# A change to a kernel

A Trainium2 kernel in Tile for eight cores. Each change is traced through the code before it is run; then its result is given, and at the end why.

## The inputs

From the reference program:

~~~python
D_MODEL = 1024
BATCH = 1
SEQ = 256
DEPTH = 2
N_META = 16
BLOCK_Q = 128
HEAD_DIM = 128
FOX_HEADS = 4
SB_HEADS = 4
FOX_WIDTH = FOX_HEADS * HEAD_DIM
SB_WIDTH = SB_HEADS * HEAD_DIM
LRU_WIDTH = 512
LRU_BLOCKS = 8
LRU_BLOCK_DIM = LRU_WIDTH // LRU_BLOCKS
LRU_C = 8.0
CONV_WIDTH = 4
N_BRANCH = 3
D_FF = 2816
N_EXPERTS = 8
TOP_K = 2
D_FF_EXPERT = 3584
N_DENSE = (DEPTH + 1) // 2
N_MOE = DEPTH // 2
RMS_EPS = 1e-6
NEG = -1e30
SPLIT_SIZES = (3 * FOX_WIDTH, FOX_HEADS, 3 * SB_WIDTH, LRU_WIDTH, LRU_WIDTH, N_BRANCH * D_MODEL)
IN_COLS = 3 * FOX_WIDTH + FOX_HEADS + 3 * SB_WIDTH + 2 * LRU_WIDTH + N_BRANCH * D_MODEL
kernel_name = 'hybrid_fox_stickbreak_rglru_moe'
_drawn_inputs = setup_float32
def setup_float32(seed: int = 0) -> dict:
    key = jax.random.key(0)
    ks = iter(jax.random.split(key, 40))
    f32 = jnp.float32
    def nrm(shape, scale):
        return jax.random.normal(next(ks), shape, f32) * scale
    u = jax.random.uniform(next(ks), (DEPTH, LRU_WIDTH), f32, 0.9, 0.999)
    a_base = u ** (1.0 / LRU_C)
    lru_lambda = jnp.log(a_base) - jnp.log1p(-a_base)
    return {
        'x': nrm((BATCH, SEQ, D_MODEL), 1.0),
        'meta_tokens': nrm((N_META, D_MODEL), 1.0),
        'g_mix': 1.0 + nrm((DEPTH, D_MODEL), 0.02),
        'w_in': nrm((DEPTH, D_MODEL, IN_COLS), D_MODEL ** -0.5),
        'b_forget': 3.0 + nrm((DEPTH, FOX_HEADS), 0.5),
        'b_gate': nrm((DEPTH, N_BRANCH * D_MODEL), 0.02),
        'conv_w': nrm((DEPTH, CONV_WIDTH, LRU_WIDTH), CONV_WIDTH ** -0.5),
        'conv_b': nrm((DEPTH, LRU_WIDTH), 0.02),
        'lru_wa': nrm((DEPTH, LRU_BLOCKS, LRU_BLOCK_DIM, LRU_BLOCK_DIM), LRU_BLOCK_DIM ** -0.5),
        'lru_ba': nrm((DEPTH, LRU_WIDTH), 0.02),
        'lru_wx': nrm((DEPTH, LRU_BLOCKS, LRU_BLOCK_DIM, LRU_BLOCK_DIM), LRU_BLOCK_DIM ** -0.5),
        'lru_bx': nrm((DEPTH, LRU_WIDTH), 0.02),
        'lru_lambda': lru_lambda,
        'w_fox_o': nrm((DEPTH, FOX_WIDTH, D_MODEL), FOX_WIDTH ** -0.5),
        'w_sb_o': nrm((DEPTH, SB_WIDTH, D_MODEL), SB_WIDTH ** -0.5),
        'w_lru_o': nrm((DEPTH, LRU_WIDTH, D_MODEL), LRU_WIDTH ** -0.5),
        'w_out': nrm((DEPTH, D_MODEL, D_MODEL), D_MODEL ** -0.5),
        'g_ffn': 1.0 + nrm((DEPTH, D_MODEL), 0.02),
        'ffn_w_gate': nrm((N_DENSE, D_MODEL, D_FF), D_MODEL ** -0.5),
        'ffn_w_up': nrm((N_DENSE, D_MODEL, D_FF), D_MODEL ** -0.5),
        'ffn_w_down': nrm((N_DENSE, D_FF, D_MODEL), D_FF ** -0.5),
        'router_w': nrm((N_MOE, D_MODEL, N_EXPERTS), D_MODEL ** -0.5),
        'moe_w_gate': nrm((N_MOE, N_EXPERTS, D_MODEL, D_FF_EXPERT), D_MODEL ** -0.5),
        'moe_w_up': nrm((N_MOE, N_EXPERTS, D_MODEL, D_FF_EXPERT), D_MODEL ** -0.5),
        'moe_w_down': nrm((N_MOE, N_EXPERTS, D_FF_EXPERT, D_MODEL), D_FF_EXPERT ** -0.5),
        'g_final': 1.0 + nrm((D_MODEL,), 0.02),
    }
def setup_float32(seed=0):
    import zlib
    import numpy as np
    out = dict(_drawn_inputs(seed))
    spreads = {}
    factors = {'b_gate': 2.87, 'lru_ba': 12.923, 'lru_bx': 7.556, 'g_final': 7.935}
    for name, (base, spread) in spreads.items():
        noise = np.random.default_rng([zlib.crc32(name.encode()), seed]).standard_normal(out[name].shape)
        drawn = base * np.exp(spread * noise) if base else spread * noise
        out[name] = __import__('jax').numpy.asarray(drawn.astype(out[name].dtype))
    for name, factor in factors.items():
        out[name] = (out[name] * factor).astype(out[name].dtype)
    return out
def setup_inputs():
    return {k: jnp.asarray(v).astype(jnp.bfloat16) for k, v in setup_float32(0).items()}
~~~

## The kernel

This version passes the check below.

~~~python
import numpy as np
import concourse.bass as bass
from concourse import mybir
from contextlib import ExitStack
BF = mybir.dt.bfloat16
HF = mybir.dt.float16
F32 = mybir.dt.float32
U32 = mybir.dt.uint32
I32 = mybir.dt.int32
A = mybir.AluOpType
AF = mybir.ActivationFunctionType
AX = mybir.AxisListType
ALL = ("core_a", "core_b", "hbm")
L = 272
NEG = -1e30
EPS = 1e-6
CAP = 96
SCALE = 128 ** -0.5
GELU_C = 0.7978845608028654
LNEXP_SET = 6
SILU_SET = 18
CH = ((0, 128), (1, 128), (2, 16))
def input_shard_spec():
    return {
        "x": (None, None, ALL),
        "meta_tokens": (None, ALL),
        "g_mix": (None, ALL),
        "conv_w": (None, None, ALL),
        "conv_b": (None, ALL),
        "lru_wa": (None, ALL, None, None),
        "lru_ba": (None, ALL),
        "lru_wx": (None, ALL, None, None),
        "lru_bx": (None, ALL),
        "lru_lambda": (None, ALL),
        "w_fox_o": (None, None, ALL),
        "w_sb_o": (None, None, ALL),
        "w_lru_o": (None, None, ALL),
        "w_out": (None, None, ALL),
        "ffn_w_gate": (None, None, ALL),
        "ffn_w_up": (None, None, ALL),
        "ffn_w_down": (None, ALL, None),
        "router_w": (None, ALL, None),
        "moe_w_gate": (None, ALL, None, None),
        "moe_w_up": (None, ALL, None, None),
        "moe_w_down": (None, ALL, None, None),
    }
def kernel(tc, ins, outs):
    nc = tc.nc
    V, S, T, P, D = nc.vector, nc.scalar, nc.tensor, nc.gpsimd, nc.sync
    mm = T.matmul
    E = mybir.EngineType
    pid = nc.partition_id()
    hbase = D.snap(pid * 128 + (pid // 4) * 1028)
    percore = np.zeros((8, 128, 8), np.float32)
    for c in range(8):
        percore[c, :, 0] = c < 4
        percore[c, :, 1] = c >= 4
        percore[c, :, 2] = c
        percore[c, :, 3] = 128 * c + np.arange(128)
        percore[c, :, 4] = NEG if c >= 4 else 0.0
        percore[c, :, 5] = -1.0 if c < 4 else 0.0
        percore[c, :, 6] = -1.0 if c >= 4 else 0.0
    percore_t = nc.inline_tensor(percore, name="percore_tab")
    def load_table(i):
        S.add_instruction(mybir.InstLoadActFuncSet(
            name=nc.get_next_instruction_name(), engine=E.Activation, ins=[], outs=[], act_func_set_id=i))
    es = ExitStack()
    with es:
        es.enter_context(nc.allow_non_contiguous_dma(reason="small parameter loads"))
        wp = es.enter_context(tc.tile_pool(name="wp", bufs=1))
        cp = es.enter_context(tc.tile_pool(name="cp", bufs=1))
        bp = es.enter_context(tc.tile_pool(name="bp", bufs=1))
        ps = es.enter_context(tc.tile_pool(name="ps", bufs=1, space=bass.MemoryType.PSUM))
        es.enter_context(tc.manual_schedule(engines={E.PE, E.Activation, E.DVE, E.Pool, E.SP}))
        def psa(shape=(128, 512), dt=F32):
            return ps.tile(list(shape), dt, name="psa", tag="a", bufs=4)
        def psb(shape=(128, 512), dt=F32):
            return ps.tile(list(shape), dt, name="psb", tag="b", bufs=2)
        def psc(shape=(128, 512), dt=F32):
            return ps.tile(list(shape), dt, name="psc", tag="c", bufs=2)
        def warm(us):
            t = psb()
            for _ in range(round(us / 0.213)):
                mm(t[:, 0:256], onesb[:], onesb[:].unsqueeze(1).to_broadcast([128, 2, 128]), start=True, stop=True)
        def wslot(tag):
            return wp.tile([128, 12288], BF, name="w" + tag, tag=tag)
        stream = []
        def push(cost, fn):
            stream.append((cost, fn))
        def release(us, after=None):
            first = True
            while stream and us > 0:
                cost, fn = stream.pop(0)
                us -= cost
                d = fn()
                if first and after is not None:
                    tc.add_manual_dep(
                        d.ins, after.ins.name,
                        mybir.DependencyInfo(mybir.DependencyClass.Sync, mybir.DependencyReason.DATA),
                        reason="weight stream pacing")
                first = False
        HG = bp.tile([128, 8, L], HF, name="HG")
        RW = bp.tile([8, 384], HF, name="RW")
        OB = bp.tile([128, 8, L], HF, name="OB")
        LB = bp.tile([128, 4, L], HF, name="LB")
        MB = bp.tile([128, 8, L], HF, name="MB")
        HT = HG[:, :, 0:256].rearrange("p r (t f) -> p r t f", t=2)
        ST = bp.tile([128, 8, 18], F32, name="STB")
        slotD = wp.tile([128, 12288], BF, name="wD", tag="D")
        FR = slotD[:, 0:8 * L].bitcast(HF).rearrange("p (r t) -> p r t", r=8)
        xt = cp.tile([128, 3, 128], BF, name="xt")
        x = ins["x"]
        D.dma_start(out=xt[16:128, 0, :], in_=x[0, 0:112, :])
        S.dma_start(out=xt[0:16, 0, :], in_=ins["meta_tokens"][:, :])
        D.dma_start(out=xt[:, 1, :], in_=x[0, 112:240, :])
        S.dma_start(out=xt[0:16, 2, :], in_=x[0, 240:256, :])
        pc = cp.tile([128, 8], F32, name="pc")
        gm = cp.tile([128, 2], BF, name="gm")
        S.dma_start(out=gm[:], in_=ins["g_mix"].rearrange("l p -> p l"))
        cwb = cp.tile([64, 2, 4], BF, name="cwb")
        pb = cp.tile([128, 3, 2], BF, name="pb")
        wab = cp.tile([64, 2, 2, 64], BF, name="wab")
        rows = cp.tile([8, 128], BF, name="rows")
        bfb = cp.tile([128, 2], BF, name="bfb")
        isF, isS, pidc, rowc, negS, mF, mS = (pc[:, i:i + 1] for i in range(7))
        def load_mix(l, tag):
            w = wslot(tag)
            wi = ins["w_in"]
            def part(cost, off, n, dst, c0=0):
                push(cost, lambda: D.dma_start(
                    out=dst[:, :, c0:c0 + n],
                    in_=wi[l, :, bass.ds(off, n)].rearrange("(k p) c -> p k c", p=128)))
            r = {}
            r["q"] = w[:, 0:1024].rearrange("p (k c) -> p k c", k=8)
            r["k"] = w[:, 1024:2048].rearrange("p (k c) -> p k c", k=8)
            r["v"] = w[:, 10248:11288].rearrange("p (k c) -> p k c", k=8)
            r["l"] = w[:, 3072:4096].rearrange("p (k c) -> p k c", k=8)
            r["g"] = [w[:, 4096 + 1024 * b:5120 + 1024 * b].rearrange("p (k c) -> p k c", k=8) for b in range(3)]
            r["fo"] = w[:, 7168:7680].rearrange("p (k c) -> p k c", k=4)
            r["so"] = w[:, 7680:8192].rearrange("p (k c) -> p k c", k=4)
            r["wo"] = w[:, 8192:9216].rearrange("p (k c) -> p k c", k=8)
            r["lo"] = w[:, 9216:9728].rearrange("p (k c) -> p k c", k=4)
            part(1.46, hbase + 1024, 128, r["v"])
            part(0.45, pid % 4 + 1536, 1, r["v"], 128)
            part(1.46, hbase, 128, r["q"])
            if l == 0:
                part(1.46, hbase + 512, 128, r["k"])
            part(0.73, pid * 64 + 3076, 64, r["l"])
            part(0.73, pid * 64 + 3588, 64, r["l"], 64)
            if l == 1:
                part(1.46, hbase + 512, 128, r["k"])
            for b in range(3):
                part(1.46, pid * 128 + (4100 + 1024 * b), 128, r["g"][b])
            push(0.4, lambda: D.dma_start(out=r["lo"], in_=ins["w_lru_o"][l].rearrange("(p k) c -> p k c", p=128)))
            push(0.73, lambda: D.dma_start(out=r["fo"], in_=ins["w_fox_o"][l].rearrange("(k p) c -> p k c", p=128)))
            push(0.73, lambda: D.dma_start(out=r["so"], in_=ins["w_sb_o"][l].rearrange("(k p) c -> p k c", p=128)))
            if l == 1:
                push(0.8, lambda: D.dma_start(out=r["wo"], in_=ins["w_out"][l].rearrange("(p k) c -> p k c", p=128)))
            return r
        def push_down(r, j):
            for a in range(4):
                push(0.79, lambda a=a: D.dma_start(
                    out=r[2][:, a, :], in_=ins["moe_w_down"][0, 0, 512 * j + 128 * a:512 * j + 128 * a + 128, :]))
        def load_moe(j, tag, down=True):
            w = wslot(tag)
            r = (
                w[:, 0:4096].rearrange("p (k c) -> p k c", k=8),
                w[:, 4096:8192].rearrange("p (k c) -> p k c", k=8),
                w[:, 8192:12288].rearrange("p (a c) -> p a c", a=4),
            )
            for i, n in ((0, "moe_w_gate"), (1, "moe_w_up")):
                for h in range(4):
                    push(0.79, lambda i=i, n=n, h=h: D.dma_start(
                        out=r[i][:, 2 * h:2 * h + 2, :],
                        in_=ins[n][0, 0, 256 * h:256 * h + 256, 512 * j:512 * j + 512].rearrange("(k p) c -> p k c", p=128)))
            if down:
                push_down(r, j)
            return r
        W = {0: load_mix(0, "A")}
        wB = wslot("B")
        fg = wB[:, 0:2816].rearrange("p (k c) -> p k c", k=8)
        fu = wB[:, 2816:5632].rearrange("p (k c) -> p k c", k=8)
        fd = wB[:, 5632:8704].rearrange("p (j c) -> p j c", j=3)
        push(2.2, lambda: D.dma_start(out=fg, in_=ins["ffn_w_gate"][0].rearrange("(k p) c -> p k c", p=128)))
        for h in range(2):
            push(1.1, lambda h=h: D.dma_start(out=fu[:, 4 * h:4 * h + 4, :], in_=ins["ffn_w_up"][0][512 * h:512 * h + 512, :].rearrange("(k p) c -> p k c", p=128)))
        for j in range(2):
            push(0.8, lambda j=j: D.dma_start(out=fd[:, j, :], in_=ins["ffn_w_down"][0, 128 * j:128 * j + 128, :]))
        push(0.6, lambda: D.dma_start(out=fd[0:96, 2, :], in_=ins["ffn_w_down"][0, 256:352, :]))
        W[1] = load_mix(1, "C")
        G = [load_moe(0, "g0"), load_moe(1, "g1")]
        load_table(LNEXP_SET)
        release(1.9)
        for i, n in enumerate(("lru_wa", "lru_wx")):
            D.dma_start(out=wab[:, :, i, :], in_=ins[n].rearrange("l o i j -> i (l o) j"))
        D.dma_start(out=pb[0:64, 2, :], in_=ins["lru_lambda"].rearrange("l c -> c l"))
        S.dma_start(out=pc[:], in_=percore_t[bass.ds(pid, 1), :, :].rearrange("o p c -> p (o c)"))
        def bias_loads():
            for l in range(2):
                S.dma_start(out=bfb[:, l:l + 1], in_=ins["b_forget"][l:l + 1, bass.ds(pid % 4, 1)].partition_broadcast(128))
            S.dma_start(out=cwb[:], in_=ins["conv_w"].rearrange("l j c -> c l j"))
        def small_loads():
            for a, n, i in ((0, "conv_b", 0), (64, "conv_b", 0), (0, "lru_ba", 1), (64, "lru_bx", 1)):
                D.dma_start(out=pb[a:a + 64, i, :], in_=ins[n].rearrange("l c -> c l"))
            late_loads()
        def late_loads():
            D.dma_start(out=rows[0:6, :], in_=ins["b_gate"].rearrange("l (b c p) -> (l b) c p", b=3, p=128)[:, bass.ds(pid, 1), :].rearrange("r c p -> r (c p)"))
            D.dma_start(out=rows[6:8, :], in_=ins["g_ffn"][:, bass.ds(pid * 128, 128)])
        onesb = cp.tile([128, 128], BF, name="onesb")
        P.memset(onesb[:], 1.0)
        identb = cp.tile([128, 128], BF, name="identb")
        P.affine_select(out=identb[:], in_=onesb[:], pattern=[[-1, 128]], compare_op=A.is_equal, fill=0.0, base=0, channel_multiplier=1)
        P.dma_start(out=W[0]["wo"], in_=ins["w_out"][0].rearrange("(p k) c -> p k c", p=128))
        onesf = cp.tile([128, 128], F32, name="onesf")
        P.memset(onesf[:], 1.0)
        onecol = onesf[:, 0:1]
        epsc = cp.tile([128, 1], F32, name="epsc")
        P.memset(epsc[:], EPS)
        rnb = cp.tile([8, 128], BF, name="rnb")
        P.memset(rnb[:], 1.0)
        P.memset(RW[:], 0.0)
        zerob = cp.tile([128, 128], BF, name="zerob")
        P.memset(zerob[:], 0.0)
        hT = bp.tile([128, L], F32, name="hT")
        hps = psa([128, L], BF)
        T.transpose(hps[:, 0:128], xt[:, 0, :], identb[:])
        T.transpose(hps[:, 128:256], xt[:, 1, :], identb[:])
        T.transpose(hps[:, 256:272], xt[0:16, 2, :], identb[0:16, 0:16])
        V.tensor_copy(out=hT[:], in_=hps[:])
        gmf = cp.tile([128, 2], F32, name="gmf")
        V.tensor_copy(out=gmf[:], in_=gm[:])
        NS = 24
        cc = es.enter_context(tc.collective(
            replica_groups=[list(range(8))],
            shared_outs=[HG[:], RW[:], OB[:], LB[:], MB[:], ST[:], slotD[:]], sems=NS))
        semi = [0]
        def bcast(out, in_, **kw):
            s = cc.sems[semi[0]]
            semi[0] += 1
            inc = cc.remote_dma_broadcast_einops(out, in_, remote_sem=s, **kw)
            cc.wait_inc(s, inc, acquire=[out])
        mpctx = tc.tile_pool(name="mp", bufs=1)
        mp = mpctx.__enter__()
        def rsqrt(out, in_, scale=1.0):
            S.activation(out=out, in_=in_, func=AF.Ln, bias=epsc[0:out.shape[0]], scale=scale)
            return S.activation(out=out, in_=out, func=AF.Exp, scale=-0.5)
        def sigmoid_tail(t):
            S.activation(out=t, in_=t, func=AF.Ln, bias=onecol[0:t.shape[0]])
            S.activation(out=t, in_=t, func=AF.Exp, scale=-1.0)
        def norm_send(g, w=2.3):
            hg = mp.tile([128, L], HF, name="hg")
            ih = V.tensor_scalar(out=hg[:], in0=hT[:], scalar1=g, scalar2=None, op0=A.mult)
            sq = mp.tile([128, L], BF, name="sq")
            S.activation(out=sq[:], in_=hT[:], func=AF.Square)
            bcast(HG[:], hg[:], repeat="R p f -> S p R f")
            if w > 2:
                warm(1.2)
            rp = psc([1, L])
            mm(rp[:], onesb[:, 0:1], sq[:], start=True, stop=True)
            row = mp.tile([1, L], HF, name="row")
            i = V.tensor_scalar(out=row[:], in0=rp[:], scalar1=1.0 / 1024, scalar2=None, op0=A.mult)
            bcast(RW[:, 0:L], row[:], repeat="R p f -> S (R p) f")
            warm(w)
            return ih, i
        def proj(wt, kk=8, src=HG):
            t = psa([wt.shape[2], L])
            for k in range(kk):
                mm(t[:], wt[:, k, :], src[:, k, :], start=(k == 0), stop=(k == kk - 1))
            return t
        def rbc_start():
            rp = psc([128, L])
            mm(rp[:], rnb[:], RW[:, 0:L], start=True, stop=True)
            rbc = mp.tile([128, L], F32, name="rbc")
            rsqrt(rbc[:], rp[:])
            return rbc
        def consts2():
            c = {}
            c["identf"] = cp.tile([128, 128], F32, name="identf")
            c["maskT"] = cp.tile([128, 128], BF, name="maskT")
            P.affine_select(out=c["maskT"][:], in_=zerob[:], pattern=[[1, 128]], compare_op=A.is_ge, fill=NEG, base=0, channel_multiplier=-1)
            V.scalar_tensor_tensor(out=c["maskT"][:], in0=identb[:], scalar=negS, in1=c["maskT"][:], op0=A.mult, op1=A.add)
            c["id2"] = cp.tile([64, 2, 64], BF, name="id2")
            for i in range(2):
                P.tensor_copy(out=c["id2"][:, i, :], in_=identb[0:64, 0:64])
            c["triI"] = cp.tile([128, L], BF, name="triI")
            P.affine_select(out=c["triI"][:], in_=onesb[:, 0:1].to_broadcast([128, L]), pattern=[[1, L]], compare_op=A.is_ge, fill=0.0, base=0, channel_multiplier=-1)
            c["maskS"] = cp.tile([128, 128], BF, name="maskS")
            P.affine_select(out=c["maskS"][:], in_=zerob[:], pattern=[[-1, 128]], compare_op=A.is_ge, fill=NEG, base=0, channel_multiplier=1)
            triS = cp.tile([128, 128], BF, name="triS")
            P.affine_select(out=triS[:], in_=onesb[:], pattern=[[-1, 128]], compare_op=A.is_ge, fill=0.0, base=0, channel_multiplier=1)
            c["triS"] = cp.tile([128, 128], BF, name="triSm")
            P.tensor_scalar(out=c["triS"][:], in0=triS[:], scalar1=mS, scalar2=None, op0=A.mult)
            c["oneS"] = cp.tile([128, 128], BF, name="oneSm")
            P.tensor_scalar(out=c["oneS"][:], in0=onesb[:], scalar1=mS, scalar2=None, op0=A.mult)
            bfn = cp.tile([128, 2], F32, name="bfn")
            V.tensor_scalar(out=bfn[:], in0=bfb[:], scalar1=-1.0, scalar2=None, op0=A.mult)
            c["bfn"] = bfn
            for t in (cx, bx, o2):
                P.memset(t[:], 0.0)
            P.memset(cx[64:65, :], 1.0)
            for t in (bx, o2):
                P.memset(t[0:1, :], 1.0)
                P.memset(t[32:33, :], 1.0)
            return c
        def consts2b(c):
            cw = cp.tile([64, 2, 4], F32, name="cw")
            V.tensor_copy(out=cw[:], in_=cwb[:])
            c["cw"] = cw
            c["dg"] = cp.tile([64, 2, 4, 128], BF, name="dg")
            for j in range(4):
                V.tensor_scalar(out=c["dg"][:, 0, j, :], in0=c["id2"][:].rearrange("p a b -> p (a b)"), scalar1=cw[:, 0, j:j + 1], scalar2=None, op0=A.mult)
            pf = cp.tile([128, 3, 2], F32, name="pf")
            V.tensor_copy(out=pf[:, 0:2, :], in_=pb[:, 0:2, :])
            V.tensor_copy(out=pf[0:64, 2, :], in_=pb[0:64, 2, :])
            c["cb"] = pf[:, 0, :]
            c["lam"] = pf[0:64, 2, :]
            nba = cp.tile([128, 2], F32, name="nba")
            V.tensor_scalar(out=nba[:], in0=pf[:, 1, :], scalar1=-1.0, scalar2=None, op0=A.mult)
            c["nba"] = nba
        def consts2c(c):
            c1 = cp.tile([64, 2, 2], F32, name="c1")
            y0 = cp.tile([64, 2], F32, name="y0")
            y1 = cp.tile([64, 2], F32, name="y1")
            V.tensor_scalar(out=y0[:], in0=c["lam"], scalar1=-1.0, scalar2=None, op0=A.mult)
            V.tensor_scalar(out=y1[:], in0=y0[:], scalar1=40.0, scalar2=None, op0=A.min)
            S.activation(out=y1[:], in_=y1[:], func=AF.Exp)
            S.activation(out=y1[:], in_=y1[:], func=AF.Ln, bias=onecol[0:64])
            V.tensor_tensor(out=y1[:], in0=y1[:], in1=y0[:], op=A.max)
            V.tensor_scalar(out=c1[:, 0, :], in0=y1[:], scalar1=-8.0, scalar2=None, op0=A.mult)
            V.tensor_scalar(out=c1[:, 1, :], in0=y1[:], scalar1=-16.0, scalar2=None, op0=A.mult)
            c["c1"] = c1
        def consts3(c):
            rp = psb([128, 8], BF)
            T.transpose(rp[:], rows[:], identb[0:8, 0:8])
            bg = cp.tile([128, 2, 3], F32, name="bg")
            V.tensor_scalar(out=bg[:].rearrange("p l b -> p (l b)"), in0=rp[:, 0:6], scalar1=-1.0, scalar2=None, op0=A.mult)
            c["bg"] = bg
            gff = cp.tile([128, 2], F32, name="gff")
            V.tensor_copy(out=gff[:], in_=rp[:, 6:8])
            c["gff"] = gff
            for j in range(4):
                P.tensor_scalar(out=c["dg"][:, 1, j, :], in0=c["id2"][:].rearrange("p a b -> p (a b)"), scalar1=c["cw"][:, 1, j:j + 1], scalar2=None, op0=A.mult)
        C = {}
        cx = cp.tile([128, L], BF, name="cx")
        bx = cp.tile([128, L], BF, name="bx")
        o2 = cp.tile([128, 128], BF, name="o2")
        chi, clo, mrow = cx[0:1, :], cx[32:33, :], bx[64:65, :]
        blk = ((0, 0, 272, 0), (1, 128, 144, 272), (2, 256, 16, 416))
        K = (128, 128, 16)
        def mixer(l, rel):
            w = W[l]
            ih, i0 = norm_send(gmf[:, l:l + 1], 2.0 if l == 0 else 2.3)
            rel("hg", ih)
            if l == 0:
                bias_loads()
                release(4.3)
                small_loads()
            rel("norm", i0)
            if l == 0:
                C.update(consts2())
            gp = [None] * 3
            gt = mp.tile([128, 3, L], F32, name="gt")
            def gate_in(b):
                V.tensor_tensor(out=gt[:, b, :], in0=gp[b][:], in1=rbc[:], op=A.mult)
                S.activation(out=gt[:, b, :], in_=gt[:, b, :], func=AF.Exp, scale=-1.0, bias=C["bg"][:, l, b:b + 1])
            cpz = psc([128, 4])
            for j in range(3):
                mm(cpz[:, j:j + 1], RW[:, 128 * j:128 * j + 128], rnb[:, 0:1], start=True, stop=True)
            rcol = mp.tile([128, 3], F32, name="rcol")
            rsqrt(rcol[:], cpz[:, 0:3])
            rbc = rbc_start()
            vp = psa([128, 3, 130])
            def vproj(j, n):
                for k in range(8):
                    mm(vp[0:n, j, 0:129], HG[:, k, 128 * j:128 * j + n], w["v"][:, k, 0:129], start=(k == 0 and j < 2), stop=(k == 7), skip_group_check=True)
            vproj(0, 128)
            vproj(1, 128)
            mm(vp[:, 2, 0:129], zerob[:], HG[:, 0, 0:129], start=True, stop=True)
            vproj(2, 16)
            qp = proj(w["q"])
            fy = mp.tile([128, 3], F32, name="fy")
            V.scalar_tensor_tensor(out=fy[:], in0=vp[:, :, 128], scalar=-1.0, in1=rcol[:], op0=A.mult, op1=A.mult)
            fm = mp.tile([128, 3], F32, name="fm")
            V.tensor_scalar(out=fm[:], in0=fy[:], scalar1=C["bfn"][:, l:l + 1], scalar2=40.0, op0=A.add, op1=A.min)
            S.activation(out=fm[:], in_=fm[:], func=AF.Exp)
            S.activation(out=fm[:], in_=fm[:], func=AF.Ln, bias=onecol)
            vt = mp.tile([128, 3, 128], HF, name="vt")
            V.tensor_tensor(out=vt[:], in0=vp[:, :, 0:128], in1=rcol[:].unsqueeze(2).to_broadcast([128, 3, 128]), op=A.mult)
            V.scalar_tensor_tensor(out=fy[:], in0=fy[:], scalar=C["bfn"][:, l:l + 1], in1=fm[:], op0=A.add, op1=A.max)
            fhi = mp.tile([128, 3], HF, name="fhi")
            flo = mp.tile([128, 3], HF, name="flo")
            V.tensor_scalar(out=fhi[:], in0=fy[:], scalar1=isF, scalar2=None, op0=A.mult)
            V.scalar_tensor_tensor(out=flo[:], in0=fy[:], scalar=isF, in1=fhi[:], op0=A.mult, op1=A.subtract)
            qT = mp.tile([128, L], HF, name="qT")
            V.scalar_tensor_tensor(out=qT[:], in0=qp[:], scalar=SCALE, in1=rbc[:], op0=A.mult, op1=A.mult)
            if l == 0:
                consts2b(C)
            kp = proj(w["k"])
            kT = mp.tile([128, 384], HF, name="kT")
            P.memset(kT[:, L:384], 0.0)
            V.tensor_tensor(out=kT[:, 0:L], in0=kp[:], in1=rbc[:], op=A.mult)
            crow = psb([1, L])
            for j, n in CH:
                for x in (fhi, flo):
                    mm(crow[:, 128 * j:L], x[0:n, j:j + 1], C["triI"][0:n, 0:L - 128 * j], start=(j == 0 and x is fhi), stop=(j == 2 and x is flo), skip_group_check=True)
            S.copy(out=chi, in_=crow[:])
            V.tensor_tensor(out=clo, in0=crow[:], in1=chi, op=A.subtract)
            zt = psc([128, 432])
            for j, q0, n, c in blk:
                mm(zt[:, c:c + n], kT[:, 128 * j:128 * j + 128], qT[:, q0:L], start=(j == 0), stop=False, skip_group_check=True)
                nd = min(n, 128)
                mm(zt[:, c:c + nd], identb[:], C["maskT"][:, 0:nd], start=False, stop=(j == 2), skip_group_check=True)
            zc = mp.tile([128, 432], F32, name="zc")
            V.tensor_scalar(out=zc[:], in0=zt[:], scalar1=40.0, scalar2=None, op0=A.min)
            s0 = psb([128, 384])
            s1 = psb([16, L])
            sblk = ((s0, 0, 0, 128, 128), (s0, 128, 128, 128, 256), (s1, 0, 256, 16, 272))
            for (t, c, q0, nq, nk) in sblk:
                mm(t[0:nq, c:c + nk], qT[:, q0:q0 + nq], kT[:, 0:nk], start=(c == 0), stop=False, skip_group_check=True)
                mm(t[0:nq, c + q0:c + q0 + nq], identb[0:nq, 0:nq], C["maskS"][0:nq, 0:nq], start=False, stop=False, skip_group_check=True)
            for (t, c, q0, nq, nk) in sblk:
                mm(t[0:nq, c:c + nk], o2[:, 0:nq], cx[:, 0:nk], start=False, stop=True, skip_group_check=True)
            S.activation(out=zc[:], in_=zc[:], func=AF.Exp)
            S.activation(out=zc[:], in_=zc[:], func=AF.Ln, bias=onecol)
            mx = mp.tile([128, 3], BF, name="mx")
            V.tensor_reduce(out=mx[:, 0:1], in_=s0[:, 0:128], axis=AX.X, op=A.max)
            V.tensor_reduce(out=mx[:, 1:2], in_=s0[:, 128:384], axis=AX.X, op=A.max)
            V.tensor_reduce(out=mx[0:16, 2:3], in_=s1[:], axis=AX.X, op=A.max)
            lp = proj(w["l"])
            def gpart(b, k0, k1):
                if gp[b] is None:
                    gp[b] = psa([128, L])
                for k in range(k0, k1):
                    mm(gp[b][:], w["g"][b][:, k, :], HG[:, k, :], start=(k == 0), stop=(k == 7))
            mT = mp.tile([128, 432], HF, name="mT")
            V.tensor_tensor(out=mT[:], in0=zc[:], in1=zt[:], op=A.max)
            mrp = psb([1, L])
            for j, n in CH:
                mm(mrp[:, 128 * j:128 * j + n], mx[0:n, j:j + 1], identb[0:n, 0:n], start=True, stop=True)
            V.tensor_scalar(out=mrow, in0=mrp[:], scalar1=mF[0:1], scalar2=None, op0=A.mult)
            xg = mp.tile([128, 3 + L], HF, name="xgl")
            P.memset(xg[0:64, 0:3], 0.0)
            V.tensor_tensor(out=xg[:, 3:3 + L], in0=lp[:], in1=rbc[:], op=A.mult)
            gx = xg[64:128, 3:3 + L]
            g2t = mp.tile([128, L], F32, name="g2")
            g2 = g2t[64:128, :]
            P.tensor_tensor(out=g2, in0=gx, in1=gx, op=A.mult)
            P.tensor_scalar(out=g2, in0=g2, scalar1=0.044715, scalar2=1.0, op0=A.mult, op1=A.add)
            P.tensor_tensor(out=g2, in0=g2, in1=gx, op=A.mult)
            for j, q0, n, c in blk:
                for i in range(j, 3):
                    a0 = (0, 128, 256)[i]
                    lt = (C["triS"] if i == j else C["oneS"])[0:K[i], :]
                    mm(zt[:, c + a0 - q0:c + n], lt, mT[0:K[i], blk[i][3]:blk[i][3] + L - a0], start=False, stop=False, skip_group_check=True)
            for j, q0, n, c in blk:
                mm(zt[0:K[j], c:c + n], cx[:, 128 * j:128 * j + K[j]], bx[:, q0:L], start=False, stop=(j == 2), skip_group_check=True)
            up = psa([128, L])
            for j in range(4):
                mm(up[:], C["dg"][:, l, j, :], xg[0:64, j:j + L], start=(j == 0), stop=(j == 3))
            u = mp.tile([128, L], HF, name="u")
            V.tensor_scalar(out=u[:], in0=up[:], scalar1=C["cb"][:, l:l + 1], scalar2=None, op0=A.add)
            pT = mp.tile([128, 432], HF, name="pT")
            S.activation(out=pT[:], in_=zt[:], func=AF.Exp)
            if l == 0:
                consts2c(C)
            dp = psc([128, L])
            for j, q0, n, c in blk:
                mm(dp[:, q0:L], onesb[0:K[j], :], pT[0:K[j], c:c + n], start=(j == 0), stop=(j == 2))
            op = psa([128, L])
            for j, q0, n, c in blk:
                mm(op[:, q0:L], vt[0:K[j], j, :], pT[0:K[j], c:c + n], start=(j == 0), stop=(j == 2))
            ri = psb([128, L])
            mm(ri[:], wab[:, l, :, :].rearrange("p a b -> p (a b)"), u[0:64, :], start=True, stop=True)
            gpart(0, 0, 8)
            gpart(1, 0, 8)
            gpart(2, 0, 8)
            av = mp.tile([64, L], F32, name="av")
            th = mp.tile([64, L], F32, name="th")
            tg = mp.tile([64, L], F32, name="tg")
            den = zc[:, 0:L]
            sg = mp.tile([128, L], F32, name="sg")
            S.activation(out=den, in_=dp[:], func=AF.Ln, scale=isF, bias=isS)
            S.activation(out=sg[:], in_=ri[:], func=AF.Exp, scale=-1.0, bias=C["nba"][:, l:l + 1])
            S.activation(out=den, in_=den, func=AF.Exp, scale=-1.0)
            S.activation(out=sg[:], in_=sg[:], func=AF.Ln, bias=onecol)
            oT = mp.tile([128, L], HF, name="oT")
            i2 = V.tensor_tensor(out=oT[:], in0=op[:], in1=den, op=A.mult)
            bcast(OB[:], oT[:], repeat="R p f -> S p R f")
            rel("o", i2)
            S.activation(out=g2, in_=g2, func=AF.Exp, scale=-2 * GELU_C)
            S.activation(out=sg[:], in_=sg[:], func=AF.Exp, scale=-1.0)
            S.activation(out=av[:], in_=sg[0:64, :], func=AF.Exp, scale=C["c1"][:, 0, l:l + 1])
            V.tensor_tensor(out=tg[:], in0=sg[64:128, :], in1=u[64:128, :], op=A.mult)
            V.tensor_scalar(out=av[:], in0=av[:], scalar1=1.0, scalar2=None, op0=A.min)
            V.tensor_tensor(out=th[:], in0=av[:], in1=av[:], op=A.mult)
            S.activation(out=g2, in_=g2, func=AF.Ln, bias=onecol[64:128])
            S.activation(out=th[:], in_=th[:], func=AF.Ln, scale=-1.0, bias=onecol[0:64])
            S.activation(out=g2, in_=g2, func=AF.Exp, scale=-1.0)
            S.activation(out=th[:], in_=th[:], func=AF.Exp, scale=0.5)
            if l == 0:
                consts3(C)
            for b in range(3):
                gate_in(b)
            g3 = mp.tile([64, L], F32, name="g3")
            P.tensor_tensor(out=g3[:], in0=g2, in1=gx, op=A.mult)
            V.tensor_tensor(out=tg[:], in0=tg[:], in1=th[:], op=A.mult)
            V.tensor_tensor_scan(out=th[:], data0=av[:], data1=tg[:], initial=0.0, op0=A.mult, op1=A.add)
            lo = mp.tile([64, L], HF, name="lo")
            i3 = V.tensor_tensor(out=lo[:], in0=th[:], in1=g3[:], op=A.mult)
            bcast(LB[:], lo[:], repeat="R (p s) f -> S (R p) s f", sizes=dict(s=4))
            rel("l", i3)
            sigmoid_tail(gt[:, 0:2, :].rearrange("p a b -> p (a b)"))
            sigmoid_tail(gt[:, 2, :])
            warm(1.7)
            yf = proj(w["fo"], 4, OB)
            m0 = mp.tile([128, L], HF, name="m0")
            m1 = mp.tile([128, L], HF, name="m1")
            V.tensor_tensor(out=m0[:], in0=gt[:, 0, :], in1=yf[:], op=A.mult)
            ysb = proj(w["so"], 4, OB[:, 4:8, :])
            V.tensor_tensor(out=m1[:], in0=gt[:, 1, :], in1=ysb[:], op=A.mult)
            V.tensor_tensor(out=m0[:], in0=m0[:], in1=m1[:], op=A.add)
            yl = proj(w["lo"], 4, LB)
            m2 = mp.tile([128, L], HF, name="m2")
            V.tensor_tensor(out=m2[:], in0=gt[:, 2, :], in1=yl[:], op=A.mult)
            mg = mp.tile([128, L], HF, name="mg")
            i4 = V.tensor_tensor(out=mg[:], in0=m2[:], in1=m0[:], op=A.add)
            bcast(MB[:], mg[:], repeat="R (p s) f -> S (R p) s f", sizes=dict(s=8))
            rel("m", i4)
            warm(3.4)
            dp2 = proj(w["wo"], 8, MB)
            V.tensor_tensor(out=hT[:], in0=dp2[:], in1=hT[:], op=A.add)
        plan0 = {"hg": 1.4, "norm": 9.9, "o": 1.5, "l": 2.0, "m": 3.0}
        mixer(0, lambda k, i: release(plan0[k], i))
        ih, i0 = norm_send(C["gff"][:, 0:1])
        release(10.5, i0)
        act = mp.tile([128, 3, L], HF, name="act")
        gt = mp.tile([128, 3, L], F32, name="gt")
        rbc = rbc_start()
        load_table(SILU_SET)
        for j, n in ((0, 128), (1, 128), (2, 96)):
            gp = psa([128, L])
            for k in range(8):
                mm(gp[0:n, :], fg[:, k, 128 * j:128 * j + n], HG[:, k, :], start=(k == 0), stop=(k == 7))
            up = psa([128, L])
            for k in range(8):
                mm(up[0:n, :], fu[:, k, 128 * j:128 * j + n], HG[:, k, :], start=(k == 0), stop=(k == 7))
            us = mp.tile([128, L], HF, name="m0")
            V.tensor_tensor(out=gt[0:n, j, :], in0=gp[0:n, :], in1=rbc[0:n, :], op=A.mult)
            ts = mp.tile([128, L], HF, name="m1")
            S.activation(out=ts[0:n, :], in_=gt[0:n, j, :], func=AF.Silu)
            V.tensor_tensor(out=us[0:n, :], in0=up[0:n, :], in1=rbc[0:n, :], op=A.mult)
            V.tensor_tensor(out=act[0:n, j, :], in0=us[0:n, :], in1=ts[0:n, :], op=A.mult)
        fo = mp.tile([128, 8, L], HF, name="fo")
        FC = ((0, 128), (1, 128), (2, 96))
        pt = [psb([128, L]), psb([128, L]), psc([128, L]), psc([128, L])]
        def fpart(b, j, n):
            mm(pt[b][:], fd[0:n, j, 128 * b:128 * b + 128], act[0:n, j, :], start=(j == 0), stop=(j == 2))
        def fevac(b):
            return (S.copy if b % 2 else V.tensor_copy)(out=fo[:, b, :], in_=pt[b][:])
        for j, n in FC[0:2]:
            for b in range(4):
                fpart(b, j, n)
        for b in range(4):
            fpart(b, *FC[2])
            fevac(b)
        for b in range(4, 8):
            pt.append(psa([128, L]))
            for j, n in FC:
                fpart(b, j, n)
            i1 = fevac(b)
        bcast(FR, fo[:], rearrange="R p S f -> S p R f")
        load_table(LNEXP_SET)
        release(1.5, i1)
        warm(3.4)
        fp = psa([128, L])
        for r in range(8):
            mm(fp[:], identb[:], FR[:, r, :], start=(r == 0), stop=(r == 7))
        V.tensor_tensor(out=hT[:], in0=fp[:], in1=hT[:], op=A.add)
        G += [load_moe(2, "A"), load_moe(3, "B"), load_moe(4, "D")]
        g8r = cp.tile([8, 128], BF, name="g8r")
        D.dma_start(out=g8r[:], in_=ins["g_ffn"][1:2, :].rearrange("o (k p) -> (o k) p", p=128))
        rwb = cp.tile([128, 8], BF, name="rwb")
        D.dma_start(out=rwb[:], in_=ins["router_w"][0, :, :])
        gF = cp.tile([128, 256], BF, name="gF")
        D.dma_start(out=gF[:], in_=ins["g_final"].rearrange("(o q f) -> o q f", o=1, q=4).to_broadcast([32, 4, 256]))
        Bk = cp.tile([128, 128], F32, name="Bk")
        P.memset(Bk[:], 1.0 / 1024)
        Bk4 = Bk[:].rearrange("p (a b) -> p a b", b=4)
        P.affine_select(out=Bk4, in_=Bk4, pattern=[[-4, 32], [0, 4]], compare_op=A.is_ge, fill=0.0, base=0, channel_multiplier=1)
        P.affine_select(out=Bk4, in_=Bk4, pattern=[[4, 32], [0, 4]], compare_op=A.is_ge, fill=0.0, base=3, channel_multiplier=-1)
        plan1 = {"hg": 0, "norm": 13.4, "o": 3.1, "l": 2.3, "m": 3.9}
        mixer(1, lambda k, i: release(plan1[k], i))
        mpctx.__exit__(None, None, None)
        G.append(load_moe(5, "C", False))
        ep = es.enter_context(tc.tile_pool(name="ep", bufs=1, reuse_waits="tile"))
        rwg = cp.tile([128, 8], F32, name="rwg")
        V.tensor_scalar(out=rwg[:], in0=rwb[:], scalar1=C["gff"][:, 1:2], scalar2=None, op0=A.mult)
        g8 = cp.tile([128, 8], BF, name="g8")
        g8f = cp.tile([128, 8], F32, name="g8f")
        g8p = psa([128, 8], BF)
        T.transpose(g8p[:], g8r[:], identb[0:8, 0:8])
        S.copy(out=g8f[:], in_=g8p[:])
        S.copy(out=g8[:], in_=g8p[:])
        iota = cp.tile([128, 128], F32, name="iota")
        P.iota(iota[:], pattern=[[1, 128]], base=0, channel_multiplier=0, allow_small_or_imprecise_dtypes=True)
        triX = cp.tile([128, 128], BF, name="triX")
        P.affine_select(out=triX[:], in_=onesb[:], pattern=[[1, 128]], compare_op=A.is_gt, fill=0.0, base=0, channel_multiplier=-1)
        identh = cp.tile([128, 128], HF, name="identh")
        P.tensor_copy(out=identh[:], in_=identb[:])
        hx = hT[:, 16:L]
        sqf = ep.tile([128, 256], HF, name="sqf")
        S.activation(out=sqf[:], in_=hx, func=AF.Square, scale=0.125)
        hb = ep.tile([128, 256], HF, name="hb")
        V.tensor_copy(out=hb[:], in_=hx)
        stp = psc([128, 2, 9])
        for t in range(2):
            mm(stp[:, t, 0:8], hT[:, 16 + 128 * t:144 + 128 * t], rwg[:], start=True, stop=True)
        for t in range(2):
            mm(stp[:, t, 8:9], sqf[:, 128 * t:128 * t + 128], onesb[:, 0:1], start=True, stop=True)
        tp = psa([128, 2, 128], HF)
        for t in range(2):
            T.transpose(tp[:, t, :], hb[:, 128 * t:128 * t + 128], identh[:])
        sts = ep.tile([128, 18], F32, name="sts")
        V.tensor_copy(out=sts[:], in_=stp[:].rearrange("p a b -> p (a b)"))
        bcast(ST[:], sts[:], repeat="R p f -> S p R f")
        htok = ep.tile([128, 2, 128], HF, name="htok")
        i1 = S.copy(out=htok[:], in_=tp[:])
        bcast(HT, htok[:], repeat="R p t f -> S p R t f")
        release(1000, i1)
        warm(3.4)
        Er = ep.tile([128, 1024], HF, name="Er")
        io2 = ep.tile([128, 1024], F32, name="io2")
        P.iota(io2[:], pattern=[[1, 1024]], base=0, channel_multiplier=0, allow_small_or_imprecise_dtypes=True)
        P.tensor_scalar(out=Er[:], in0=io2[:], scalar1=rowc, scalar2=None, op0=A.is_equal)
        sm = ep.tile([128, 2, 9], F32, name="sm")
        V.tensor_reduce(out=sm[:].rearrange("p a b -> p (a b)"), in_=ST[:].rearrange("p r f -> p f r"), axis=AX.X, op=A.add)
        rt = ep.tile([128, 2], F32, name="rt")
        rsqrt(rt[:], sm[:, :, 8], 64.0 / 1024)
        m8 = ep.tile([128, 2, 8], F32, name="m8")
        i8 = ep.tile([128, 2, 8], U32, name="i8")
        for t in range(2):
            V.max(out=m8[:, t, :], in_=sm[:, t, 0:8])
        for t in range(2):
            V.max_index(out=i8[:, t, :], in_max=m8[:, t, :], in_values=sm[:, t, 0:8])
        ixf = ep.tile([128, 2, 2], F32, name="ixf")
        V.tensor_copy(out=ixf[:], in_=i8[:, :, 0:2])
        se = ep.tile([128, 2, 2], F32, name="se")
        V.tensor_scalar(out=se[:], in0=ixf[:], scalar1=pidc, scalar2=None, op0=A.is_equal)
        selb = ep.tile([128, 2], BF, name="selb")
        V.tensor_tensor(out=selb[:], in0=se[:, :, 0], in1=se[:, :, 1], op=A.add)
        pp = psc([128, 4])
        mm(pp[:, 0:2], triX[:], selb[:], start=True, stop=False)
        mm(pp[:, 1:2], onesb[:], selb[:, 0:1], start=False, stop=True)
        for t in range(2):
            mm(pp[:, 2:3], onesb[:], selb[:, t:t + 1], start=(t == 0), stop=(t == 1))
        warm(0.9)
        rs = ep.tile([128, 2], F32, name="rs")
        V.tensor_tensor(out=rs[:], in0=rt[:], in1=selb[:], op=A.mult)
        pos = ep.tile([128, 3], F32, name="pos")
        V.tensor_copy(out=pos[:], in_=pp[:, 0:3])
        Sg = ep.tile([128, 2, CAP], HF, name="Sg")
        for t in range(2):
            V.tensor_scalar(out=Sg[:, t, :], in0=iota[:, 0:CAP], scalar1=pos[:, t:t + 1], scalar2=rs[:, t:t + 1], op0=A.is_equal, op1=A.mult)
        xg = ep.tile([128, 8, CAP], HF, name="xg")
        for h in range(2):
            xgp = psc([128, 4, CAP])
            for k in range(4):
                for t in range(2):
                    mm(xgp[:, k, :], HT[:, 4 * h + k, t, :], Sg[:, t, :], start=(t == 0), stop=(t == 1))
            V.tensor_tensor(out=xg[:, 4 * h:4 * h + 4, :], in0=xgp[:], in1=g8[:, 4 * h:4 * h + 4].unsqueeze(2).to_broadcast([128, 4, CAP]), op=A.mult)
        dd = ep.tile([128, 2], F32, name="dd")
        V.tensor_tensor(out=dd[:], in0=m8[:, :, 1], in1=m8[:, :, 0], op=A.subtract)
        V.tensor_tensor(out=dd[:], in0=dd[:], in1=rt[:], op=A.mult)
        S.activation(out=dd[:], in_=dd[:], func=AF.Exp)
        load_table(SILU_SET)
        p1 = ep.tile([128, 2], F32, name="p1")
        V.tensor_scalar(out=p1[:], in0=dd[:], scalar1=1.0, scalar2=None, op0=A.add)
        V.reciprocal(out=p1[:], in_=p1[:])
        wt = ep.tile([128, 2], F32, name="wt")
        V.tensor_tensor(out=wt[:], in0=dd[:], in1=se[:, :, 1], op=A.mult)
        V.tensor_tensor(out=wt[:], in0=wt[:], in1=se[:, :, 0], op=A.add)
        V.tensor_tensor(out=wt[:], in0=wt[:], in1=p1[:], op=A.mult)
        Sw = ep.tile([128, 2, CAP], HF, name="Sw")
        for t in range(2):
            V.tensor_scalar(out=Sw[:, t, :], in0=iota[:, 0:CAP], scalar1=pos[:, t:t + 1], scalar2=wt[:, t:t + 1], op0=A.is_equal, op1=A.mult)
        SwT = ep.tile([CAP, 2, 128], HF, name="SwT")
        cnt = ep.tile([1, 1], I32, name="cnt")
        V.tensor_copy(out=cnt[:], in_=pos[0:1, 2:3])
        acs = {}
        yT = []
        def down(j, a0=0, a1=4):
            if not yT:
                yT.extend((psc([128, 4, CAP]), psc([128, 4, CAP])))
            ac = acs[j]
            wd = G[j][2]
            for a in range(a0, a1):
                for f in range(8):
                    mm(yT[f // 4][:, f % 4, :], wd[:, a, 128 * f:128 * f + 128], ac[:, a, :], start=(j == 0 and a == 0 and f % 4 == 0), stop=(j == 5 and a == 3), skip_group_check=True)
        def last_down(a):
            for h in range(2):
                mm(yps[h][:], acs[6][:, a, :], G[6][2][:, a, 512 * h:512 * h + 512], start=(a == 0), stop=(a == 3), skip_group_check=True)
        ops = {}
        def residual(t, h, o):
            ops[t, h] = o
            mm(o[:], hb[:, 128 * t:128 * t + 128], Er[:, 512 * h:512 * h + 512], start=True, stop=False)
        for j in range(7):
            wg, wu, wd = G[j]
            gp = psa([128, 4, CAP])
            up = psa([128, 4, CAP])
            for a in range(4):
                for k in range(8):
                    mm(gp[:, a, :], wg[:, k, 128 * a:128 * a + 128], xg[:, k, :], start=(k == 0), stop=(k == 7))
            sl = ep.tile([128, 4, CAP], F32, name="sl", bufs=2)
            S.activation(out=sl[:], in_=gp[:], func=AF.Silu)
            for a in range(4):
                for k in range(8):
                    mm(up[:, a, :], wu[:, k, 128 * a:128 * a + 128], xg[:, k, :], start=(k == 0), stop=(k == 7))
            ac = ep.tile([128, 4, CAP], HF, name="ac", bufs=2)
            V.tensor_tensor(out=ac[:], in0=sl[:], in1=up[:], op=A.mult)
            acs[j] = ac
            if j == 0:
                swp = psc([CAP, 2, 128], HF)
                for t in range(2):
                    T.transpose(swp[:, t, :], Sw[:, t, :], identh[:])
                V.tensor_copy(out=SwT[:], in_=swp[:])
            if 1 <= j <= 4:
                down(j - 1)
            if j == 4:
                down(4)
            if j == 1:
                G.append(load_moe(6, "g0", False))
                push_down(G[5], 5)
                push_down(G[6], 6)
                release(1000)
        down(5)
        yTs = ep.tile([128, 8, CAP], HF, name="yTs")
        S.copy(out=yTs[:, 0:4, :], in_=yT[0][:])
        V.tensor_copy(out=yTs[:, 4:8, :], in_=yT[1][:])
        yps = [psb([CAP, 512]), psb([CAP, 512])]
        for t in range(2):
            for h in range(2):
                residual(t, h, psa([128, 512]))
            last_down(t)
        for f in range(8):
            mm(yps[f // 4][:, 128 * (f % 4):128 * (f % 4) + 128], yTs[:, f, :], identh[:], start=False, stop=False, skip_group_check=True)
        last_down(2)
        last_down(3)
        nv = nc.values_load(cnt[0:1, 0:1], min_val=0, max_val=256)
        with tc.If(nv > CAP):
            sp_ = wslot("g1")
            wg2 = sp_[:, 0:1024].rearrange("p (k c) -> p k c", k=8)
            wu2 = sp_[:, 1024:2048].rearrange("p (k c) -> p k c", k=8)
            wd2 = sp_[:, 2048:3072]
            xd = sp_[:, 3072:5120].bitcast(HF).rearrange("p (k c) -> p k c", k=8)
            wbc = sp_[:, 5120:5632].bitcast(F32)
            act2 = sp_[:, 5632:6144].bitcast(F32)
            ach = sp_[:, 6144:6400].bitcast(HF)
            dgr = sp_[:, 6400:6656].bitcast(HF).rearrange("p (t c) -> p t c", t=2)
            dgw = sp_[:, 6656:6912].bitcast(HF).rearrange("p (t c) -> p t c", t=2)
            w2 = ep.tile([128, 2], F32, name="w2")
            V.tensor_scalar(out=w2[:], in0=pos[:, 0:2], scalar1=float(CAP), scalar2=None, op0=A.is_ge)
            V.tensor_tensor(out=w2[:], in0=w2[:], in1=wt[:], op=A.mult)
            for t in range(2):
                V.tensor_scalar(out=dgr[:, t, :], in0=identh[:], scalar1=rt[:, t:t + 1], scalar2=None, op0=A.mult)
                V.tensor_scalar(out=dgw[:, t, :], in0=identh[:], scalar1=w2[:, t:t + 1], scalar2=None, op0=A.mult)
            gps, ups = psc([128, 256]), psc([128, 256])
            for t in range(2):
                mm(gps[:, 128 * t:128 * t + 128], onesb[:], dgw[:, t, :], start=True, stop=True)
            V.tensor_copy(out=wbc, in_=gps[:])
            for k in range(8):
                for t in range(2):
                    mm(ups[:, 128 * t:128 * t + 128], HT[:, k, t, :], dgr[:, t, :], start=True, stop=True)
                V.tensor_scalar(out=xd[:, k, :], in0=ups[:], scalar1=g8f[:, k:k + 1], scalar2=None, op0=A.mult)
            with tc.For_i(0, 28) as fi:
                f0 = fi * 128
                D.dma_start(out=wg2, in_=ins["moe_w_gate"][0, 0, :, bass.ds(f0, 128)].rearrange("(k p) c -> p k c", p=128))
                D.dma_start(out=wu2, in_=ins["moe_w_up"][0, 0, :, bass.ds(f0, 128)].rearrange("(k p) c -> p k c", p=128))
                D.dma_start(out=wd2, in_=ins["moe_w_down"][0, 0, bass.ds(f0, 128), :])
                for k in range(8):
                    mm(gps[:], wg2[:, k, :], xd[:, k, :], start=(k == 0), stop=(k == 7))
                for k in range(8):
                    mm(ups[:], wu2[:, k, :], xd[:, k, :], start=(k == 0), stop=(k == 7))
                S.activation(out=act2, in_=gps[:], func=AF.Silu)
                V.tensor_tensor(out=act2, in0=act2, in1=ups[:], op=A.mult)
                V.tensor_tensor(out=ach, in0=act2, in1=wbc, op=A.mult)
                for t in range(2):
                    for h in range(2):
                        mm(ops[t, h][:], ach[:, 128 * t:128 * t + 128], wd2[:, 512 * h:512 * h + 512], start=False, stop=False, skip_group_check=True)
        load_table(LNEXP_SET)
        y = ep.tile([CAP, 1024], HF, name="y")
        V.tensor_copy(out=y[:, 0:512], in_=yps[0][:])
        S.copy(out=y[:, 512:1024], in_=yps[1][:])
        part = ep.tile([128, 2, 1024], HF, name="part")
        A2 = OB[:, :, 0:256]
        for h in range(2):
            for t in range(2):
                mm(ops[t, h][:], SwT[:, t, :], y[:, 512 * h:512 * h + 512], start=False, stop=True)
        for t in range(2):
            for h in range(2):
                (V.tensor_copy if h == 0 else S.copy)(out=part[:, t, 512 * h:512 * h + 512], in_=ops[t, h][:])
            bcast(A2[64 * t:64 * t + 64, :, :], part[:, t, :], rearrange="R (S p) (q f) -> S (p q) R f", sizes=dict(q=4))
        warm(2.9)
        hp = psa([128, 256])
        for r in range(8):
            mm(hp[:], identb[:], A2[:, r, :], start=(r == 0), stop=(r == 7))
        ss = ep.tile([128, 1], F32, name="ss")
        junk = ep.tile([128, 256], BF, name="junk")
        S.activation(out=junk[:], in_=hp[:], func=AF.Square, accum_out=ss[:])
        nps = psc([128, 4])
        mm(nps[:, 0:1], Bk[:], ss[:], start=True, stop=True)
        rf = ep.tile([128, 1], F32, name="rf")
        rsqrt(rf[:], nps[:, 0:1])
        fin = ep.tile([128, 256], BF, name="fin")
        V.scalar_tensor_tensor(out=fin[:], in0=hp[:], scalar=rf[:], in1=gF[:], op0=A.mult, op1=A.mult)
        F = MB[:, :, 0:256].bitcast(BF)
        for t in range(2):
            bcast(F[64 * t:64 * t + 64, :, :], fin[64 * t:64 * t + 64, :], repeat="R p f -> S p R f")
        for t in range(2):
            (S, D)[t].dma_start(
                out=outs[0][0, 128 * t:128 * t + 128, :].rearrange("(s p) (q f) -> (p q) s f", s=8, q=4),
                in_=F[64 * t:64 * t + 64, :, :])
~~~

## The check

Each version is built for the chip and then run in the instruction-level simulator with its race detector on. The run must end, and the outputs must be finite and agree with the reference within bounds. A version can fail by a data race, a semaphore race, a deadlock, NaN or inf, wrong values, a read of memory that it has not written, or a refusal by the build. The simulator fills memory that was never written with NaN and refuses most reads of bytes that still belong to an earlier tile. Tile gives a tile its slot at its first write; tiles of one tag take their slots in the order in which the code first writes them, while other ready work may be reordered; a deadlock over slots is found when the kernel is built.

## Change 1, to the kernel above

~~~diff
--- before.py
+++ after.py
@@ -570,7 +570,7 @@
             i1 = fevac(b)
         bcast(FR, fo[:], rearrange="R p S f -> S p R f")
         load_table(LNEXP_SET)
-        release(1.5, i1)
+        release(2.3, i1)
         warm(3.4)
         fp = psa([128, L])
         for r in range(8):
@@ -582,7 +582,8 @@
         rwb = cp.tile([128, 8], BF, name="rwb")
         D.dma_start(out=rwb[:], in_=ins["router_w"][0, :, :])
         gF = cp.tile([128, 256], BF, name="gF")
-        D.dma_start(out=gF[:], in_=ins["g_final"].rearrange("(o q f) -> o q f", o=1, q=4).to_broadcast([32, 4, 256]))
+        gF4 = cp.tile([4, 256], BF, name="gF4")
+        D.dma_start(out=gF4[:], in_=ins["g_final"].rearrange("(q f) -> q f", q=4))
         Bk = cp.tile([128, 128], F32, name="Bk")
         P.memset(Bk[:], 1.0 / 1024)
         Bk4 = Bk[:].rearrange("p (a b) -> p a b", b=4)
@@ -597,6 +598,9 @@
         V.tensor_scalar(out=rwg[:], in0=rwb[:], scalar1=C["gff"][:, 1:2], scalar2=None, op0=A.mult)
         g8 = cp.tile([128, 8], BF, name="g8")
         g8f = cp.tile([128, 8], F32, name="g8f")
+        gFp = psa([128, 256])
+        mm(gFp[:], identb[0:4, 0:4].unsqueeze(1).to_broadcast([4, 32, 4]), gF4[:], start=True, stop=True)
+        S.copy(out=gF[:], in_=gFp[:])
         g8p = psa([128, 8], BF)
         T.transpose(g8p[:], g8r[:], identb[0:8, 0:8])
         S.copy(out=g8f[:], in_=g8p[:])
@@ -788,16 +792,18 @@
                         mm(ops[t, h][:], ach[:, 128 * t:128 * t + 128], wd2[:, 512 * h:512 * h + 512], start=False, stop=False, skip_group_check=True)
         load_table(LNEXP_SET)
         y = ep.tile([CAP, 1024], HF, name="y")
-        V.tensor_copy(out=y[:, 0:512], in_=yps[0][:])
-        S.copy(out=y[:, 512:1024], in_=yps[1][:])
+        for h in range(2):
+            for g, cp_ in ((0, V.tensor_copy), (1, S.copy)):
+                cp_(out=y[:, 512 * h + 256 * g:512 * h + 256 * g + 256], in_=yps[h][:, 256 * g:256 * g + 256])
         part = ep.tile([128, 2, 1024], HF, name="part")
         A2 = OB[:, :, 0:256]
-        for h in range(2):
-            for t in range(2):
+        for t in range(2):
+            for h in range(2):
                 mm(ops[t, h][:], SwT[:, t, :], y[:, 512 * h:512 * h + 512], start=False, stop=True)
         for t in range(2):
             for h in range(2):
-                (V.tensor_copy if h == 0 else S.copy)(out=part[:, t, 512 * h:512 * h + 512], in_=ops[t, h][:])
+                for g, cp_ in ((0, V.tensor_copy), (1, S.copy)):
+                    cp_(out=part[:, t, 512 * h + 256 * g:512 * h + 256 * g + 256], in_=ops[t, h][:, 256 * g:256 * g + 256])
             bcast(A2[64 * t:64 * t + 64, :, :], part[:, t, :], rearrange="R (S p) (q f) -> S (p q) R f", sizes=dict(q=4))
         warm(2.9)
         hp = psa([128, 256])
~~~

### Trace

1. Hunks in order.
 - (a) `release(1.5, i1)` becomes `release(2.3, i1)`: the stream list, tags g0/g1/A/B, the SP queue.
 - (b) `gF` loses its broadcast DMA. New `gF4` [4,256] BF in `cp` is loaded by SP as `(q f) -> q f`.
 - (c) New `gFp` (PSUM tag "a", [128,256] F32), one matmul, one `S.copy` into `gF`.
 - (d) `y` is evacuated in quarters: VectorE takes columns 0:256 of each `yps[h]`, ScalarE 256:512.
 - (e) The four closing matmuls run t outer, h inner.
 - (f) `part` is evacuated in quarters, both engines on each `ops[t,h]`.

2. (a) How many pieces does the stream give up?
 - Before `release(10.5, i0)`, the plan-0 releases reach W[1]'s first gate part: "o" ends on W[1] v; "l" takes 0.45, 1.46, 0.73; "m" takes 0.73, 1.46, 1.46.
 - `release(10.5)` takes two gates (2.92), lo, fo, so and wo, 5.58 in all. That leaves 4.92, so seven pieces of G[0] at 0.79 go.
 - The old 1.5 popped two more (9 in all). The new 2.3 pops three: 2.3, 1.51, 0.72, then -0.07. That makes 10.
 - All of W[1] was already out, so `mixer(1)` reads written weights.

3. (a) Could the extra piece push a later release into a busy slot?
 - In mixer 1, "hg" pops 0, "norm" 13.4/0.79 pops 17, "o" pops 4, "l" 3 and "m" 5: 29.
 - Old total is 38, new 39. G[0], G[1] and G[2] take 36, so B receives three pieces instead of two, all at "m".
 - Slot B held `fg`, `fu`, `fd`, whose last reads are the `fpart` matmuls, before mixer 1. Slot A held W[0], last read by `proj(w["wo"], 8, MB)` in mixer 0.
 - D is reached only by `release(1000, i1)`. No SP load waits on a consumer coded after it, so no slot cycle appears. The tenth piece goes to g0, which has no earlier tile. The manual dependency stays on the first popped DMA and points back to `i1`, already traced.

4. (b) Is the load shaped right, and does `gF4` fit?
 - `g_final` is absent from the shard spec, so it has 1024 elements: q=4, f=256 matches `gF4`.
 - Growth is 512 bytes per partition. Rough total at the peak with `mp` open: six 24 KiB weight slots 147456, `bp` 17664, `cp` about 12300, `mp` about 28400, roughly 206 thousand bytes. The skill's SBUF page leaves about 208 KiB (212992), so the margin is near 7 KB.
 - `gF` now gets its slot at its copy after mixer 1, as `rwg` and `iota` do; the sum above already counts it.

5. (c) Does the matmul rebuild the old `gF`?
 - Stationary: `identb[0:4, 0:4].unsqueeze(1).to_broadcast([4, 32, 4])`, column m = 4a+b holding ident[p,b]. Row m of the output is therefore gF4[m mod 4].
 - Column 0 gives q=0, column 5 gives q=1, column 127 gives q=3.
 - The old DMA had shape [32,4,256] into 128 partitions, so partition 4a+q held q. These agree.
 - Each sum is one g times 1 plus three zeros, so F32 to bf16 is exact.

6. (c) Are the operands legal?
 - Both are bf16 and both start at partition 0 with K=4. The output is 128 partitions by 1 KiB, inside one bank, written by TensorE and read by ScalarE.
 - Is a three-dimensional stationary pattern with a zero step accepted? The SBUF page says an operand is a start plus step/count pairs, with dim 0 the partition; here the later pairs are (0,32),(1,4).
 - `warm` uses the same kind of repeat on the moving side, but no printed line uses it on the stationary side. The Trainium skill's fast-weight-load rule gives a column step range from -1023 to 1024, which does not exclude zero, yet says nothing of a two-level column pattern. The builder's own check is not printed. This stays the doubtful point, without a line that refuses it.

7. (c) Who orders `gF4`, `gFp`, `gF`?
 - SP writes `gF4` before mixer 1's releases, PE reads it after `dp2`, ScalarE reads `gFp`. `fin` reads `gF` on VectorE much later. Tile tracks each of these tile accesses.
 - Tag "a" has four buffers. The last four users are `yf`, `ysb`, `yl`, `dp2`, so `gFp` takes `yf`'s slot, read by `m0` long before. `g8p` takes `ysb`'s and `tp` takes `yl`'s.
 - The rotation shifts by one. For j=0, `gp` takes `dp2`'s slot, read by the `hT` add.
 - At the residuals, four new tiles replace `gp`/`up` of j=5 and j=6, all read by the Silu and the `ac` multiply issued before. `hp` replaces `ops[0,0]`, read by its `part` copies. No wait points forward.

8. (d) Do the two engines collide in one bank?
 - `yps[0]` is one 2 KiB bank (512 F32). VectorE reads 0:256 and ScalarE reads 256:512 on the same quadrants.
 - The PSUM page counts two reads by different engines on one bank × quadrant as a collision, disjoint columns included. Unordered, this would be the fault.
 - Under Tile the pair is inside one tensor, and same-bank pairs of two engines within a tensor are serialized, so ScalarE waits for VectorE in h=0. In h=1 VectorE reads `yps[1]`, a different bank, while ScalarE may still be on `yps[0]`.
 - No wait or critical section in the printed lines bypasses that tracking; `manual_schedule` names the engines and is not shown to turn it off.

9. (d) Are the quarters complete? Starts are 0, 256, 512, 768, each 256 wide: all 1024 columns for 96 partitions. The matmul on `y[:, 512h:512h+512]` depends on both writers. `cp_` does not rebind `cp`, and `g` is not read later as another name.

10. (e) Order is now (0,0), (0,1), (1,0), (1,1). Each `ops[t,h]` owns a bank whose group opened with `start=True` in `residual`, so no bits are cleared across groups. The dynamic-expert matmuls come earlier on the same queue.

11. (f) For t=0, h=0: VectorE copies 0:256, ScalarE 256:512 of `ops[0,0]`. For h=1 they take 512:768 and 768:1024. t=1 repeats this on other banks.
 - Same-bank reads are serialized as in step 8, and the waits always run from ScalarE to an earlier VectorE copy, so there is no cycle.
 - `bcast` sends `part[:, t, :]` after four traced writers. The number of broadcasts, and thus of `cc.sems`, does not change.

12. Weighing. Values match, slots rotate without a forward wait, and the stream change stays inside free slots. The riskiest new access is the shared-bank read of `yps[h]` and `ops[t,h]` by two engines, closed by Tile's same-bank serialization within a tensor. The leftover doubt is a build refusal of the repeated stationary pattern in `mm(gFp[:], ...)`. The forecast is a pass.

Verdict before the run: it passes the check (chance of passing: 80 in 100).

### Result

The version was refused by the build.

~~~text
AssertionError: matmul: the stationary operand (lhsT) lowers to [[128, 4], [0, 32], [1, 4]], which must be a [K, M] pattern with exactly one free dimension (got 3 dims including the partition dim); slice or rearrange lhsT so its free dims merge (the compiler back end: "RHS AP can only have one free dimension")
~~~

## Trying a fix

The message refuses a matmul whose stationary operand lowers to [[128, 4], [0, 32], [1, 4]], where [K, M] with one free dimension is required. It is `identb[0:4, 0:4].unsqueeze(1).to_broadcast([4, 32, 4])` in the added `mm(gFp[:], ...)`: `identb` has a row of 128 elements, 4 partitions are taken, the repeat adds step 0 count 32, and the columns give step 1 count 4. Steps 0 and 1 cannot merge. Step 6 named this doubt and left it open. A repair can supply the same 128 columns stored contiguously on 4 partitions. Swapping operands would put 256 on the output partitions, so a small tile filled by one copy is the nearest cure. The repeat in `warm` is on the moving side; the other printed stationary operands have one free dimension or merge into one, as `wab` does.

~~~diff
--- before.py
+++ after.py
@@ -600,5 +600,7 @@
         g8f = cp.tile([128, 8], F32, name="g8f")
         gFp = psa([128, 256])
-        mm(gFp[:], identb[0:4, 0:4].unsqueeze(1).to_broadcast([4, 32, 4]), gF4[:], start=True, stop=True)
+        id4 = cp.tile([4, 128], BF, name="id4")
+        V.tensor_copy(out=id4[:].rearrange("p (a b) -> p a b", b=4), in_=identb[0:4, 0:4].unsqueeze(1).to_broadcast([4, 32, 4]))
+        mm(gFp[:], id4[:], gF4[:], start=True, stop=True)
         S.copy(out=gF[:], in_=gFp[:])
         g8p = psa([128, 8], BF)
~~~

`id4[:]` is a plain [4, 128] operand, and column 4a+b holds the same identity column b, so `gF` keeps its values. The copy reads the repeated pattern on VectorE, where repeated inputs are already used. The tile adds 256 bytes per partition to `cp`, against a margin near 7 KB. The build stopped early, so a second fault in the split evacuations may still show; the same-bank ordering inside one tensor speaks against it. Chance of passing: 87 in 100.

The patched version passed the check.

The run confirms that the build accepts the contiguous operand and that the outputs agree with the reference; the patched version was not run on a chip. The patch cures the fault for the check. It keeps every part of the change and gives up only 256 bytes per partition and one VectorE copy. No other printed matmul needs the same repair. The split evacuations passed with the rest, and no run tested them alone.

## Why change 1 failed

The deciding rule is the builder's, quoted in its message: in a matmul without DoubleRow, as here, the free pairs of a stationary operand have to merge into a single one. A repeat of step 0 around a run of step 1 cannot merge, since one step would have to return to the start after each run. Before the change, the printed matmuls met the rule with plain slices or, for `wab`, a flattening `rearrange`.

On a chip. The build refuses this version, so no program exists and nothing reaches a chip.

The trace in hindsight. Step 6 reached the right operand and asked the right question, then left it open: "This stays the doubtful point, without a line that refuses it." Step 12 turned that doubt into a pass. The pairs were already written out in step 6, so the failure to merge was on the page. The general start-plus-pairs form from the SBUF page was taken as enough for a role that is narrower. The printed code gave a hint the other way: `warm` puts its `to_broadcast` on the third, moving operand, while `wab[:, l, :, :].rearrange("p a b -> p (a b)")` is flattened before it serves as the stationary one. The Trainium skill's TensorE page also describes the weight load by one count of columns, and fast weight load by a single column step.

Step 3's counts hold: 9 + 29 and 10 + 29 pieces, less the 36 of `G[0]`, `G[1]` and `G[2]`, leave slot B two pieces before the change and three after it.

To carry over. When the stationary operand of a matmul without DoubleRow becomes a broadcast or multi-dimensional view, write out its step/count pairs and check that the free ones merge into a single one; a repeat that is used on the moving side does not show that the stationary side takes it.
